# A change to a kernel

A Trainium2 kernel in raw Bass. Each change is traced through the code before it is run; then its result is given, and at the end why.

## The inputs

From the reference program:

~~~python
D_MODEL = 1024
BATCH = 1
SEQ = 512
DEPTH = 2
DEC_BATCH = 8
DEC_SEQ = 8
PAST_LEN = 2048
PAGE_SIZE = 128
HEAD_DIM = 64
N_HEADS = D_MODEL // HEAD_DIM
H_A = N_HEADS // 2
KVH_A = 2
G_A = H_A // KVH_A
H_B = N_HEADS - H_A
CMP_LEN = 32
CMP_STRIDE = 16
CMP_HIDDEN = 2 * HEAD_DIM
SEL_LEN = 64
SEL_TOP = 16
WIN_A = 512
DIL_CONFIGS = ((128, 1), (512, 4), (2048, 16))
WIN_B = 2048
D_FF = 4 * D_MODEL
BLOCK = 128
RMS_EPS = 1e-6
NEG = -1e30
FORCE = 1e9
SCALE = HEAD_DIM ** -0.5
SPLITS = (H_A * HEAD_DIM, 2 * KVH_A * HEAD_DIM, 2 * KVH_A * HEAD_DIM, 2 * KVH_A * HEAD_DIM,
          3 * H_A, H_B * HEAD_DIM, 2 * H_B * HEAD_DIM)
D_IN = sum(SPLITS)
kernel_name = 'nsa_dilated_hybrid_decode'
_drawn_inputs = setup_inputs
def setup_inputs(seed: int = 0) -> dict:
    key = jax.random.key(seed)
    ks = jax.random.split(key, 20)
    n_pages = PAST_LEN // PAGE_SIZE
    n_used = DEC_BATCH * n_pages
    n_pool = -(-(n_used * 5) // 4)
    nrm = jax.random.normal
    f32 = jnp.float32
    page_table = jax.random.permutation(ks[0], n_pool)[:n_used].reshape(DEC_BATCH, n_pages).astype(jnp.int32)
    return {
        'x_prompt': nrm(ks[1], (BATCH, SEQ, D_MODEL), f32),
        'x_sample': nrm(ks[2], (DEC_BATCH, DEC_SEQ, D_MODEL), f32),
        'cache_kv_cmp': nrm(ks[3], (DEPTH, n_pool, PAGE_SIZE, 2, KVH_A, HEAD_DIM), f32),
        'cache_kv_sel': nrm(ks[4], (DEPTH, n_pool, PAGE_SIZE, 2, KVH_A, HEAD_DIM), f32),
        'state_kv_win': nrm(ks[5], (DEPTH, DEC_BATCH, min(WIN_A, PAST_LEN), 2, KVH_A, HEAD_DIM), f32),
        'state_kv_dil': nrm(ks[6], (DEPTH, DEC_BATCH, min(WIN_B, PAST_LEN), 2, H_B, HEAD_DIM), f32),
        'page_table': page_table,
        'norm_attn': 1.0 + 0.02 * nrm(ks[7], (DEPTH, D_MODEL), f32),
        'w_in': nrm(ks[8], (DEPTH, D_MODEL, D_IN), f32) * D_MODEL ** -0.5,
        'cmp_pe': 0.1 * nrm(ks[9], (DEPTH, 2, CMP_LEN, HEAD_DIM), f32),
        'cmp_w1': nrm(ks[10], (DEPTH, 2, CMP_LEN, HEAD_DIM, CMP_HIDDEN), f32) * (CMP_LEN * HEAD_DIM) ** -0.5,
        'cmp_w2': nrm(ks[11], (DEPTH, 2, CMP_HIDDEN, HEAD_DIM), f32) * CMP_HIDDEN ** -0.5,
        'w_out': nrm(ks[12], (DEPTH, D_MODEL, D_MODEL), f32) * D_MODEL ** -0.5,
        'norm_mlp': 1.0 + 0.02 * nrm(ks[13], (DEPTH, D_MODEL), f32),
        'w_up': nrm(ks[14], (DEPTH, D_MODEL, D_FF), f32) * D_MODEL ** -0.5,
        'w_down': nrm(ks[15], (DEPTH, D_FF, D_MODEL), f32) * D_FF ** -0.5,
        'norm_final': 1.0 + 0.02 * nrm(ks[16], (D_MODEL,), f32),
    }
def setup_inputs(seed=0):
    import zlib
    import numpy as np
    out = dict(_drawn_inputs(seed))
    spreads = {}
    factors = {}
    for name, (base, spread) in spreads.items():
        noise = np.random.default_rng([zlib.crc32(name.encode()), seed]).standard_normal(out[name].shape)
        drawn = base * np.exp(spread * noise) if base else spread * noise
        out[name] = __import__('jax').numpy.asarray(drawn.astype(out[name].dtype))
    for name, factor in factors.items():
        out[name] = (out[name] * factor).astype(out[name].dtype)
    return out
~~~

## The kernel

This version passes the check below. Parts that the changes do not touch are left out, as marked.

~~~python
from contextlib import ExitStack
import concourse.bass as bass
import numpy as np
from concourse import mybir
F32 = mybir.dt.float32
I32 = mybir.dt.int32
ALU = mybir.AluOpType
ACT = mybir.ActivationFunctionType
X = mybir.AxisListType.X
ds = bass.ds
P = 128
D = 1024
KT = D // P
DEPTH = 2
SEQ = 512
NB, NS = 8, 8
ROWS_S = NB * NS
PAST = 2048
PAGE = 128
NPG = PAST // PAGE
POOL = 160
HD = 64
NT = 5
# ... lines 24 to 30 left out
WIN = 512
# ... lines 32 to 40 left out
NZ = len(Z_CHUNKS) * NT
NZT = 5 * NT
FIRST = ("ident", "mhalf", "all_ones")
STG = 4
# ... lines 45 to 49 left out
NU = len(UNITS)
U_UP, U_END = 4, NU
WS, SS = 4, 3
STEPS_A, STEPS_D = 8, 4
STEPS, ROUNDS = STEPS_A + STEPS_D, 4
AHEAD, TO_T, TO_PV = 4, 3, 4
STEPS_L = ROUNDS * STEPS
TD_PTC, TD_SD, TD_PTW, TD_PTD, TD_PTS, TD_N = 0, 1, 2, 3, 4, 6
TD_BANK = {TD_PTC: 1, TD_SD: 0, TD_PTW: 1, TD_PTD: 0, TD_PTS: 1, TD_PTS + 1: 0}
SC_KTC, SC_S, SC_NEW, SC_WIN, SC_VC, SC_IMP, SC_SEL, SC_LEAST, SC_SUM, SC_OUT, SC_N = 0, 1, 2, 3, 4, 5, 6, 8, 9, 10, 11
# ... lines 60 to 66 stand in the diff
K_NEAR = NEAR + NS
AT_NEAR, AT_FAR = P, P + K_NEAR
KEYS_D = AT_FAR + FAR
KA, KB = 4 * P + 16 * K_NEAR, 16 * FAR
BATCH_ROWS, at_ = {}, 0
for piece_, n_ in (("dilated_k", P * (KA + 2 * KB)), ("dilated_v_last", P * CH), ("dilated_v", NEAR * (ND_TILES - 1) * CH),
# ... lines 73 to 141 left out
        self.sem, self.per, self.unit = ctx.enter_context(nc.semaphore(name)), per, unit
    def at(self, i, k):
        return i * (self.per * self.unit) + (k * self.unit + 1)
def build(nc, i, o):
    ctx = ExitStack()
    with ctx:
        def sb(name, *shape, dt=F32):
            return ctx.enter_context(nc.sbuf_tensor(name, list(shape), dt))
        def load_sem(name, per):
            return Count(ctx, nc, name, per, 16)
        def ev(name, per):
            return Count(ctx, nc, name, per)
        const = {n: sb("c_" + n, *a.shape) for n, a in constants().items() if n in FIRST}
        packed, at = sb("constants", *shape_constants()["constants"].shape), 0
# ... lines 156 to 158 left out
                at += a.shape[1]
        ident, slopes = const["ident"], const["slopes"]
# ... lines 161 to 169 stand in the diff
        ncbias = sb("ncbias", P, 2)
        gate = sb("gate", P, NT, 24)
        sgate = sb("sgate", P, NB, 3)
        ktcp = sb("ktcp", P, 2, NCK_P)
        vcp = sb("vcp", 2 * NCK_P, 128)
        qd = sb("qd", P, NB, 64)
        qdb = sb("qdb", P, 4, NB, NS, 2)
# ... lines 177 to 187 left out
        def part(at, *shape, rows=slice(0, P)):
            n = int(np.prod(shape))
            v = zone[rows, at:at + n]
            if len(shape) == 1:
                return v
            names = "abcd"[:len(shape)]
            return v.rearrange(f"p ({' '.join(names)}) -> p {' '.join(names)}",
                               **dict(zip(names[1:], shape[1:])))
# ... lines 196 to 199 left out
        W = 11328
# ... lines 201 to 203 left out
        stg_at = W + 8100
# ... lines 205 to 219 left out
        he, hid = part(m, 256), part(m + 256, 2, 256)
        ktc, vc = part(m + 768, 128), part(m + 896, 128)
        s_c = part(m + 1024, 128, rows=slice(0, 64))
        ptc = part(m + 1152, 64)
        s_win = part(m + 1216, 576, rows=high)
        s_d = part(m + 2048, KEYS_D)
        d_own = part(m + 1792, 512)
        o_own = part(m + 2496, 2, P)
# ... lines 228 to 233 stand in the diff
        uT = [part(9216, KT, TOK), part(13824, KT, TOK)]
        m1_sb, m16_sb, m167_sb = part(18432, 2, HALF), part(19008, 2, HALF), part(19584, 2, HALF)
        c22_sb, c21_sb, c12_sb = part(20160, 2, HALF), part(20736, 2, HALF), part(21312, 2, HALF)
        n_at = (9216, 13824)
        xsq, xsum = [part(a, 2, 2, TOK) for a in n_at], [part(a + 4 * TOK, TOK) for a in n_at]
        scales = part(n_at[1] + 5 * TOK, NT, P)
# ... lines 240 to 246 stand in the diff
        x_ld = [load_sem(f"rows_loaded{t}", 0) for t in range(NT)]
        gain_ld, comp_ld = load_sem("gains_loaded", 0), load_sem("compression_loaded", 3)
# ... lines 249 to 251 left out
        x_tr, x_put, x_h = ev("rows_transposed", 2 * NT), ev("rows_kept", 2 * NT), ev("rows_gained", 2 * NT)
        sq, sq_pair, sq_add = ev("squares", 8), ev("squares_paired", 3), ev("squares_added", 4)
        n_sum, n_eps, n_pow = ev("norm_sums", 1), ev("norm_means", 1), ev("norm_powers", 1)
        n_rec, n_diag, n_scale = ev("norm_inverses", 1), ev("norm_diagonals", 1), ev("norm_scales", 2)
        h_rdy, w_gain = ev("gained", 16), ev("weights_gained", 16)
        z_mm = ev("z_products", NZ)
        z_stg = ev("z_staged", NZ)
        z_tr = ev("z_transposed", NZT)
        z_te = ev("z_transposed_kept", NZT)
        z_v = ev("z_values_kept", 3 * NT - 1)
        g_exp = ev("gates_exp", NT)
# ... lines 263 to 268 left out
        z_out = [load_sem(f"z_stored{s}", slot_n[s]) for s in range(STG)]
# ... lines 270 to 275 left out
        hid_p, hexp_p, hdone_p = ev("prompt_hidden", 2), ev("prompt_hidden_exp", 2), ev("prompt_hidden_done", 2)
        kvc_p, kvc_pk = ev("prompt_compressed", 2), ev("prompt_compressed_kept", 2)
        a_s, a_sb, a_e = ev("scores", STEPS_L), ev("scores_biased", 2 * STEPS_L), ev("probs", 2 * STEPS_L)
        a_w, a_n = ev("row_weights", STEPS_L), ev("probs_weighted", 2 * STEPS_L)
        a_t, a_o = ev("probs_transposed", 2 * STEPS_L), ev("outputs", STEPS_L)
        a_pt = ev("first_head_kept", STEPS_L), ev("second_head_kept", STEPS_L)
        c_s, c_b, c_e, c_w, c_n, c_t, c_k = (ev("chunk_" + n, ROUNDS) for n in (
            "scores", "scores_biased", "probs", "row_weights", "probs_weighted", "probs_transposed", "probsT_kept"))
        a_bias = ev("head_bias", 8)
        a_q, a_g = ev("pair_copies", 12), ev("pair_gates", ROUNDS)
        s_q, s_clear = ev("batch_queries", 1), ev("query_strips_cleared", 1)
        og_a, og_d = ev("sparse_pair_kept", ROUNDS), ev("dilated_pair_kept", ROUNDS)
        sel_ld, win_ld = load_sem("selected_loaded", NPG), load_sem("window_loaded", 1)
        kda_ld, kdb_ld = load_sem("dilated_ka_loaded", 2), load_sem("dilated_kb_loaded", 1)
        vd_ld = load_sem("dilated_v_loaded", 4)
# ... lines 291 to 296 stand in the diff
        s_bm = ev("selection_bias", 1)
        s_mask = ev("selection_mask", 1)
        s_gs = ev("group_sums_scaled", 1)
        s_least, s_pad = ev("half_max", 1), ev("selected_padded", 1)
        d_scaled, o_scaled = ev("dilated_out_scaled", 1), ev("sparse_out_scaled", 2)
        oa_full, od_full = ev("sparse_out", 1), ev("dilated_out", 1)
        pts_act, ptk_act = ev("selected_probs_kept", 1), ev("probsT_of_batch_kept", 5)
        kv_act = ev("chunk_keys_values_kept", 2)
# ... lines 305 to 311 stand in the diff
        m1_kept, m_taken = ev("m1_kept", NU), ev("unit_banks_taken", 6 * NU)
        x_add, acc_add, r_mul = ev("residual_added", 12 + 32), ev("blocks_added", 24), ev("blocks_scaled", 32)
        th_rdy, td_rdy = ev("h_combined", 20), ev("u_combined", 16)
        u_relu, u_sq = ev("u_relu", 16), ev("u_squared", 16)
        tail = ev("last_weights_used", 1)
        y_tr, y_kept = ev("final_transposed", 2 * NT), [ev(f"final_kept{n}", NT) for n in range(2)]
        fin_out = [load_sem(f"final_stored{n}", 1) for n in range(2)]
        win_out = load_sem("window_state_stored", 0)
        waits_taken_sp, waits_taken_act, waits_taken_pool, waits_taken_pe, waits_taken_dve = (
            ctx.enter_context(nc.semaphore(f"waits_taken_{e}")) for e in ("sp", "act", "pool", "pe", "dve"))
# ... lines 322 to 333 stand in the diff
            for c in by_engine[name]:
                eng.sem_inc(c.sem, 1)
        block = ctx.enter_context(nc.Block())
        def z_kind(n):
            return Z_CHUNKS[n // NT][0], n % NT
# ... lines 339 to 343 left out
        def load_window(eng, l, b):
            eng.dma_start(kw_sb.rearrange("p g f -> p (g f)"), of_batch("window", l, b, P)).then_inc(win_ld.sem, 16)
# ... lines 346 to 475 left out
        def _(act):
# ... lines 477 to 511 left out
            def out_rows(n, l):
                kind, t = z_kind(n)
                R, L = ROWS[t], ds(l, 1)
# ... lines 515 to 545 left out
            def project(l):
                for n in range(NZ):
                    kind, t = z_kind(n)
                    R = ROWS[t]
# ... lines 550 to 583 left out
            def prompt_hidden_exp(l):
                for s in range(2):
# ... lines 586 to 588 left out
                    nc.scalar.activation(he[:, 0:2 * NCK_P], bank[2 + s][:, 0:2 * NCK_P], ACT.Exp,
                                         scale=-1.0, bias=ncbias[:, s:s + 1]).then_inc(hexp_p.sem, 1)
            def step_probs(l, g, m):
                n, w, slot = g * STEPS + m, step_keys(m), m % 4
                for k in range(2):
                    act.wait_ge(a_sb.sem, a_sb.at(l, 2 * n + k + 1))
                    at = 2 * slot + k
                    nc.scalar.activation(
                        p_sb[:, slot, k, 0:w], p_sb[:, slot, k, 0:w], ACT.Exp, scale=-1.0,
                        bias=stat[:, 16 + at:17 + at], accum_out=stat[:, 32 + at:33 + at]).then_inc(a_e.sem, 1)
            def keep_first_head(l, g, m):
# ... lines 600 to 603 left out
                copy(p_pt[m % 2][:, 0, 0:w], bank[4][:, 0:w]).then_inc(a_pt[0].sem, 1)
            def keep_pair(l, g, q, B, done):
                act.wait_ge(a_o.sem, a_o.at(l, g * STEPS + done))
                act.sem_inc(waits_taken_act, 1)
                return copy(hT[:, ds(q, 1), 0:SEQ].rearrange("p o c -> p (o c)"), B[:])
            def prompt_steps(l, g, first, last, ends):
                for m in range(first, last):
                    if m >= TO_T and (m - TO_T < STEPS or not ends):
                        keep_first_head(l, *in_round(g, m - TO_T))
                    if m < STEPS or not ends:
                        step_probs(l, *in_round(g, m))
                    if m == 6:
                        act.wait_ge(c_b.sem, c_b.at(l, g + 1))
                        nc.scalar.activation(p_c, p_c, ACT.Exp).then_inc(c_e.sem, 1)
                    if m == 9:
                        act.wait_ge(c_t.sem, c_t.at(l, g + 1))
                        copy(p_ptc, bank[7][low, :]).then_inc(c_k.sem, 1)
# ... lines 621 to 624 left out
            for t in range(NT):
                R = ROWS[t]
# ... lines 627 to 633 left out
            act.sem_inc(h_rdy.sem, 16)
            act.dma_start(packed[:], i["constants"]).then_inc(c_ld.sem, 16)
            act.dma_start(pages[0:1, :], i["page_table"].rearrange("(o b) g -> o (b g)", o=1)).then_inc(c_ld.sem, 16)
            with act.Fori(0, DEPTH) as l:
                project(l)
                prompt_steps(l, 0, 2, AHEAD, False)
# ... lines 640 to 653 stand in the diff
                        nc.scalar.activation(scores, scores, ACT.Exp, scale=-1.0, bias=stat[rows, 23 + n:24 + n],
                                             accum_out=stat[rows, 27 + n:28 + n]).then_inc(s_exp.sem, 1)
                    act.wait_ge(kda_used.sem, kda_used.at(it, 1))
                    act.dma_start(kda[:, 0:KB], of_batch("dilated_k", l, b, P)[:, KA + KB:]).then_inc(kda_ld.sem, 16)
                    act.wait_ge(sc_full.sem, sc_full.at(it, SC_KTC + 1))
                    copy(ktc, bank[SC_BANK[SC_KTC]][:, 0:P]).then_inc(kv_act.sem, 1)
                    act.wait_ge(sc_used.sem, sc_used.at(it, U_S + 1))
# ... lines 661 to 670 left out
                    copy(ptw[0:64, 4, :], B[0:64, 256:320]).then_inc(ptk_act.sem, 1)
                    act.wait_ge(td_used.sem, td_used.at(it, 1))
                    probs(s_d, 3, slice(0, P))
                    if more:
                        act.wait_ge(td_full.sem, td_full.at(it, TD_SD + 1))
                        load_dilated_k(act, l, b + 1)
                    act.wait_ge(td_full.sem, td_full.at(it, TD_PTD + 1))
# ... lines 678 to 694 stand in the diff
                    hidden_exp(l * NB + b + 1, HID_BANK)
                batch(NB - 1, False)
                keep_m1(l, 0)
                for u, (kind, c, j) in enumerate(UNITS):
                    if u + 1 < NU and u + 1 != U_UP:
                        keep_m1(l, u + 1)
                    if kind == "up":
                        act.wait_ge(m_taken.sem, m_taken.at(l, 6 * u + 6))
# ... lines 703 to 718 left out
            for t in range(NT):
                R = ROWS[t]
                act.wait_ge(y_tr.sem, y_tr.at(0, 2 * t + 2))
                nc.scalar.activation(x_rows[0:R, t, CH:D], bank[2 * (t % 2) + 1][0:R, :], ACT.Copy,
                                     scale=stat[0:R, 8 + t:9 + t]).then_inc(y_kept[1].sem, 1)
# ... lines 724 to 732 left out
        def _(pool):
# ... lines 734 to 757 left out
            with pool.Fori(0, DEPTH) as l:
# ... lines 759 to 761 left out
                for n in range(NZ):
# ... lines 763 to 765 left out
                    if n == NZT + 1:
                        pool.wait_ge(z_te.sem, z_te.at(l, NZT))
                        pool.sem_inc(waits_taken_pool, 1)
                        pair_copy(p_q, qaT[:, 0:1, :]).then_inc(a_q.sem, 1)
                    R = ROWS[t]
                    src, at, w = {"cs": (384, 0, 128), "wg": (128, 128, 128), "vb": (0, 256, 512)}[kind]
                    if t == 4:
                        src = {"cs": 128, "wg": 0}[kind]
                    dst = vst[:, t, at:at + w] if t < 4 else vsm[:, at:at + w]
# ... lines 775 to 780 stand in the diff
                    pool.wait_ge(a_w.sem, a_w.at(l, n + 1))
                    pool.sem_inc(waits_taken_pool, 1)
                    for k in range(2):
                        p = p_sb[:, slot, k, 0:w]
                        inverse = sm[:, 2 * slot + k:2 * slot + k + 1]
                        if m < STEPS_A:
                            last = nc.gpsimd.tensor_scalar(p, p, inverse, p_gate[:, m % 4, k, 1 + m // 4:2 + m // 4],
# ... lines 788 to 792 left out
                def pair_round(g, more):
# ... lines 794 to 800 left out
                    for m in range(STEPS):
# ... lines 802 to 813 left out
                        if m == 6:
                            pool.wait_ge(c_w.sem, c_w.at(l, g + 1))
                            pool.sem_inc(waits_taken_pool, 1)
                            nc.gpsimd.tensor_tensor(
                                p_c.rearrange("p t k n -> p (t k) n"), p_c.rearrange("p t k n -> p (t k) n"),
                                sm[:, 56:64].unsqueeze(2).to_broadcast([P, 8, NCK_P]), ALU.mult).then_inc(c_n.sem, 1)
                        if m == 9 and more:
                            pool.wait_ge(a_s.sem, a_s.at(l, g * STEPS + STEPS_A))
                            pool.sem_inc(waits_taken_pool, 1)
                            pair_copy(p_q, qaT[:, ds(g + 1, 1), :]).then_inc(a_q.sem, 1)
                pool.wait_ge(g_rdy.sem, g_rdy.at(l, 3))
                pool.sem_inc(waits_taken_pool, 1)
# ... lines 826 to 831 stand in the diff
                    for a, block in ((0, 0), (0, 1), (0, 3), (1, 1), (1, 3), (2, 0)):
                        half = min(block, 1)
# ... lines 834 to 863 left out
                with pool.Fori(0, NB - 1) as b:
                    it = l * NB + b
                    selection_bias(it)
                    pool.wait_ge(sc_full.sem, sc_full.at(it, SC_SEL + 2))
                    pool.wait_ge(td_full.sem, td_full.at(it, TD_SD + 1))
                    pool.sem_inc(waits_taken_pool, 1)
                    batch_queries(b + 1)
# ... lines 871 to 876 stand in the diff
                pool.sem_inc(waits_taken_pool, 1)
# ... lines 878 to 884 left out
        def _(pe):
            begin(pe, "tensor")
            mm, tr = nc.tensor.matmul, nc.tensor.transpose
            def rows_transposes():
                for t in range(NT):
                    R = ROWS[t]
# ... lines 891 to 1016 left out
            def z_transposes(l, n):
# ... lines 1018 to 1020 left out
                R = ROWS[t]
# ... lines 1022 to 1135 left out
            def step_outputs(l, g, m):
# ... lines 1137 to 1144 left out
                for c in range(w // P):
                    for k, rows in enumerate((low, high)):
                        if m < STEPS_A:
                            at = m // 4 * P + k * HD
                            v, B, first = vst[:, c, at:at + HD], bank[6], m == 0
                        else:
                            v, B, first = p_vd[:, c, k * HD:(k + 1) * HD], bank[7], m == STEPS_A
# ... lines 1152 to 1161 left out
            def chunk_probs_transposes(l, g):
                pe.wait_ge(c_n.sem, c_n.at(l, g + 1))
                pe.sem_inc(waits_taken_pe, 1)
                for t in range(4):
                    last = tr(bank[7][low, t * P:(t + 1) * P], p_c[:, t].rearrange("p k n -> p (k n)"), ident[:])
                last.then_inc(c_t.sem, 1)
            def chunk_outputs(l, g):
# ... lines 1169 to 1183 stand in the diff
                        step_scores(l, *in_round(g, m))
                    if m == 5:
                        chunk_scores(l, g)
                    if m >= TO_T and (m - TO_T < STEPS or not ends):
                        step_transposes(l, *in_round(g, m - TO_T))
                    if ends and m == STEPS:
# ... lines 1190 to 1210 stand in the diff
            rows_transposes()
            pe.wait_ge(x_h.sem, x_h.at(0, 2 * NT))
            with pe.Fori(0, DEPTH) as l:
                project(l)
                pe.wait_ge(z_stg.sem, z_stg.at(l, NZ))
                pe.sem_inc(waits_taken_pe, 1)
# ... lines 1217 to 1226 left out
                def batch(it, more):
# ... lines 1228 to 1259 left out
                    pe.wait_ge(kv_act.sem, kv_act.at(it, 1))
                    pe.sem_inc(waits_taken_pe, 1)
                    mm(bank[SC_BANK[SC_S]][low, 0:P], q_a, ktc, start=True, stop=True).then_inc(sc_full.sem, 1)
                    B = bank[SC_BANK[SC_NEW]]
                    mm(B[high, 0:64], q_a, knw[:], start=True, stop=True, skip_group_check=True)
# ... lines 1265 to 1274 stand in the diff
                                  start=(k == 0), stop=(k == 1), skip_group_check=True)
                    last.then_inc(sc_full.sem, 1)
                    pe.wait_ge(s_gs.sem, s_gs.at(it, 1))
                    pe.sem_inc(waits_taken_pe, 1)
                    mm(bank[SC_BANK[SC_IMP]][:, 0:P], gs[:], s_c, start=True, stop=True).then_inc(sc_full.sem, 1)
                    pe.wait_ge(td_used.sem, td_used.at(it, 0))
# ... lines 1281 to 1283 left out
                    for u in range(2):
                        pe.wait_ge(sc_used.sem, sc_used.at(it, (U_S, U_WIN)[u] + 1))
                        pe.sem_inc(waits_taken_pe, 1)
                        for h, rows in enumerate((low, high)):
                            last = mm(bank[SC_BANK[SC_SEL + u]][rows, :], q_a,
                                      kvsel[:, 8 * h + 4 * u:8 * h + 4 * u + 4, 0:128], start=True, stop=True,
                                      skip_group_check=True)
# ... lines 1291 to 1298 left out
                    for c in range(5):
                        R = P if c < 4 else 64
# ... lines 1301 to 1343 left out
                    tr(B[low, 64:P], s_sel[low, PAST // 2:PAST // 2 + 64], ident[low, 0:64])
                    mm(B[:, 0:1], const["both_halves"][:], stat[:, 31:32], start=True, stop=True,
# ... lines 1346 to 1352 stand in the diff
                            pe.wait_ge(td_used.sem, td_used.at(it, 2))
                        if c == 4:
                            pe.wait_ge(pts_act.sem, pts_act.at(it, 1))
                        for h, rows in enumerate((low, high)):
                            mm(O[rows], pts[:, c, rows], kvsel[:, 8 * h + c, 128:256], start=(c == 0),
                               stop=(c == 7 and h == 1), skip_group_check=True)
                    pe.wait_ge(sc_used.sem, sc_used.at(it, U_SUM + 1))
# ... lines 1360 to 1366 stand in the diff
                    for p in range(4):
                        mm(B[:, 32 + p * NS:32 + (p + 1) * NS], d_own[:, p * P:(p + 1) * P], const["own_step"][:],
                           start=(p == 0), stop=False, skip_group_check=True)
                    for e in range(2):
                        if e:
                            pe.wait_ge(o_scaled.sem, o_scaled.at(it, 2))
                        last = mm(B[:, 0:32], o_own[:, e, :], const["own_query"][:], start=False, stop=(e == 1),
# ... lines 1374 to 1382 stand in the diff
                pe.wait_ge(og_d.sem, og_d.at(l, ROUNDS))
# ... lines 1384 to 1389 left out
            for t in range(NT):
                R = ROWS[t]
# ... lines 1392 to 1403 left out
        def _(dve):
            begin(dve, "vector")
            V = nc.vector
            class Order:
                def __init__(self, count, rnd, first=0):
                    self.sem, self.count, self.rnd, self.k, self.first = count.sem, count, rnd, 0, first
                def next(self):
                    self.k += 1
                    return self.count.at(self.rnd, self.first + self.k)
# ... lines 1413 to 1663 left out
            for t in range(NT):
                R = ROWS[t]
# ... lines 1666 to 1673 left out
            with dve.Fori(0, DEPTH) as l:
# ... lines 1675 to 1724 left out
                dve.sem_inc(waits_taken_dve, 1)
# ... lines 1726 to 1728 left out
                with dve.Fori(0, ROUNDS - 1) as g:
                    prompt_steps(l, g, AHEAD, STEPS + AHEAD, False)
# ... lines 1731 to 1747 stand in the diff
                    order = Order(ch_s, it)
                    new, put = ds(b * 64, 64), ds(b * NS + SEQ, NS)
                    def new_scores(dst, src, bias, least):
                        V.scalar_tensor_tensor(dst, src, -1.0, bias, ALU.mult, ALU.add).then_inc(order.sem, 1)
                        dve.wait_ge(order.sem, order.next())
# ... lines 1753 to 1831 left out
                    dve.wait_ge(oa_full.sem, oa_full.at(it, 1))
                    dve.sem_inc(waits_taken_dve, 1)
                    own_rows(1, bank[3][:, 0:P], sm[:, 27:28])
                    B = small(SC_OUT)
                    V.tensor_copy(hT[:, :, put], B[:, 0:64].rearrange("p (q t) -> p q t", q=8)).then_inc(sc_used.sem, 1)
                    dve.wait_ge(sc_used.sem, sc_used.at(it, U_OUT + 1))
# ... lines 1838 to 1843 stand in the diff
                    hidden_batch(l * NB + b + 1, HID_BANK)
                batch(NB - 1)
                dve.wait_ge(out_put.sem, out_put.at(l * NB + NB - 1, 1))
                for q in range(4):
                    combine_tokens(l, hT, t_h, th_rdy, 0, q)
# ... lines 1849 to 1873 left out
            for t in range(NT):
                R = ROWS[t]
# ... lines 1876 to 1878 left out
def laid_out(inputs):
    a = {n: np.asarray(v) for n, v in inputs.items()}
    put = {n: a[n] for n in ("x_prompt", "x_sample", "page_table", "w_in")}
# ... lines 1882 to 1889 left out
    def unit(kind, c, j):
# ... lines 1891 to 1894 left out
            w = w[:, c * D:(c + 1) * D, :]
# ... lines 1896 to 1903 stand in the diff
        v = v.reshape(v.shape[:-2] + (P,))
        return np.concatenate([np.swapaxes(k, -1, -2), v], -1)
    put["cache_kv_sel"] = kt_and_v(a["cache_kv_sel"])
    win = a["state_kv_win"]
    window = kt_and_v(win.reshape(DEPTH, NB, 4, P, 2, 2, HD)).transpose(0, 1, 3, 2, 4)
    put["state_kv_win"] = win.reshape(DEPTH, NB, WIN, 256)
    dil = a["state_kv_dil"]
    put["state_kv_dil"] = dil.reshape(DEPTH, NB, PAST, D)
    last = dil[:, :, PAST - P:]
# ... lines 1913 to 1943 left out
~~~

## The check

Each version is built for the chip and then run in the instruction-level simulator with its race detector on. The run must end, and the outputs must be finite and agree with the reference within bounds. A version can fail by a data race, a semaphore race, a deadlock, NaN or inf, wrong values, a read of memory that it has not written, or a refusal by the build. The simulator fills memory that was never written with NaN and refuses most reads of bytes that still belong to an earlier tile.

## Change 1, to the kernel above

~~~diff
--- before.py
+++ after.py
@@ -60,7 +60,7 @@
 SC_BANK = {SC_KTC: 2, SC_S: 4, SC_NEW: 2, SC_WIN: 5, SC_IMP: 3, SC_SEL: 4, SC_SEL + 1: 5, SC_VC: 7, SC_LEAST: 2, SC_SUM: 2,
            SC_OUT: 6}
 U_S, U_NEW, U_WIN, U_IMP, U_SEL, U_LEAST, U_SUM, U_OUT, U_N = 0, 1, 2, 3, 4, 6, 7, 8, 9
-HID_BANK, FIRST_HID = (4, 5), (2, 3)
+HID_BANK, FIRST_HID = (4, 5, 7), (2, 3, 1)
 EX_CMP, EX_WIN, EX_DIL, EX_SEL = 1, 2, 3, 4
 ND_TILES, ND_A = 13, 5
 NEAR, FAR = 96, 96
@@ -161,9 +161,10 @@
         xT = sb("xT", P, KT, TOK)
         hT = sb("hT", P, KT, TOK)
         gains = sb("gains", P, 2 * DEPTH + 1, KT)
-        w1_combos = sb("w1", P, SS * 3 * 4 * P)
-        w1 = w1_combos[:, 0:2 * 16 * 128].rearrange("p (s i h) -> p s i h", s=2, i=16)
-        combos = w1_combos[:].rearrange("p (s b k c) -> p s b k c", s=SS, b=3, k=4)
+        w1_combos = sb("w1", P, 3 * 2 * 8 * P)
+        w1 = w1_combos[:, 0:2 * 16 * P].rearrange("p (s i h) -> p s i h", s=2, i=16)
+        w1_sum = w1_combos[:, 2 * 16 * P:].rearrange("p (s i h) -> p s i h", s=2, i=8)
+        combos = w1_combos[:, 0:SS * 3 * 4 * P].rearrange("p (s b k c) -> p s b k c", s=SS, b=3, k=4)
         w2 = sb("w2", P, 2, HD)
         pe_in = sb("pe_in", P, 2, 16)
         cbias = sb("cbias", P, 2)
@@ -228,6 +229,15 @@
         kw_sb = part(stg_at, 4, 256)
         ptw = part(stg_at + 1024, 5, 64)
         ptd = part(stg_at + 1344, 3, P)
+        at_sums = 6656 + KA + KB
+        second = part(at_sums, 2, 2, 65)
+        summed = part(at_sums + 260, 2, 2, P)
+        hes = [he, part(stg_at + 1728, 256)]
+        assert at_sums + 772 <= W and stg_at + 1984 <= 21900
+        def by_page(v):
+            return v.rearrange("p k (g m) -> p k g m", m=4)
+        def by_head(v):
+            return v.rearrange("p (g k m) -> p k g m", k=2, m=4)
         gb, gm = part(m + 2496, 192, rows=low), part(m + 2048, 192)
         x_rows = part(0, NT, D)
         t_h, t_d = part(0, 4, 4, HALF), part(4608, 4, 4, HALF)
@@ -240,7 +250,7 @@
         assert W + 4760 <= m and m + 2752 <= stg_at and stg_at + 2048 <= 21900
         wunit = ring[:].rearrange("p r f -> p (r f)").rearrange("p (s b k c) -> p s b k c", s=WS, b=4, k=4)
         raw = ring[:, 0, :]
-        rawt = raw.rearrange("p (g s k i n) -> p g s k i n", g=NPG, s=2, k=2, i=8)
+        rawt = raw.rearrange("p (g s i e x) -> p g s i e x", g=NPG, s=2, i=8, e=2)
         kvsel = ring[:, 1, :].rearrange("p (g f) -> p g f", g=NPG)
         bank = [ctx.enter_context(nc.psum_tensor(f"bank{n}", [P, 512], F32)) for n in range(8)]
         first_ld, c_ld = load_sem("first_constants_loaded", 0), load_sem("constants_loaded", 0)
@@ -291,6 +301,9 @@
         kd_new = ev("dilated_new_keys", 1)
         td_full, td_used = ev("bank01_full", TD_N), ev("bank01_used", 2)
         sc_full, sc_used = ev("small_banks_full", SC_N), ev("small_banks_used", U_N)
+        w1_add = ev("compress_weights_added", 1)
+        h_second, h_first, raw_sum = ev("second_half_products", 2), ev("first_half_products", 2), ev("raw_pairs_added", 2)
+        h_pad, h_kept, h_sum = ev("second_half_padded", 1), ev("second_half_kept", 1), ev("hidden_summed", 2)
         h_full, s_hexp, h_done = ev("hidden_full", 2), ev("hidden_exp", 2), ev("hidden_done", 2)
         s_exp = ev("sample_probs", 4)
         s_max = ev("sample_max", 2)
@@ -305,7 +318,7 @@
         out_put = ev("sample_out_kept", 1)
         win_pv = ev("window_out", 1)
         kda_used = ev("dilated_ka_used", 1)
-        ch_h = ev("vector_order_hidden", 4)
+        ch_h = ev("vector_order_hidden", 6)
         ch_l, ch_a, ch_s = ev("vector_order_layer", CH_L), ev("vector_order_prompt", CH_A), ev("vector_order_batch", CH_S)
         s_comb = ev("weights_combined", 4 * NU)
         ma_full, mb_full, mc_full = ev("bank_a_full", 2 * NU), ev("bank_b_full", 3 * NU), ev("bank_c_full", 2 * NU)
@@ -322,12 +335,12 @@
         by_engine = {
             "sync": [first_ld, *x_ld, gain_ld, comp_ld, *w_ld, *u_ld, copies, raw_p, raw_ld, sel_ld,
                      win_ld, kda_ld, kdb_ld, vd_ld, win_out],
-            "scalar": [c_ld, x_put, sq, h_rdy, w_gain, m1_kept, z_stg, g_exp, hexp_p, a_e, a_pt[0], c_e, c_k, og_a, og_d, s_hexp, s_exp, pts_act, ptk_act, kv_act, u_relu, u_sq, y_kept[1], *z_out, *fin_out],
-            "gpsimd": [n_pow, z_v, s_bm, s_comb, a_q, a_g, a_n, c_n, s_q, s_clear, s_pad, kd_new],
+            "scalar": [c_ld, x_put, sq, h_rdy, w_gain, m1_kept, z_stg, g_exp, hexp_p, a_e, a_pt[0], c_e, c_k, og_a, og_d, h_kept, s_hexp, s_exp, pts_act, ptk_act, kv_act, u_relu, u_sq, y_kept[1], *z_out, *fin_out],
+            "gpsimd": [n_pow, z_v, s_bm, s_comb, a_q, a_g, a_n, c_n, s_q, s_clear, s_pad, kd_new, w1_add, raw_sum],
             "tensor": [x_tr, n_sum, n_scale, z_mm, z_tr, sg_mm, ct_p, hid_p, kvc_p, a_s, a_t, a_o, c_s, c_t, td_full,
-                       h_full, sc_full, oa_full, od_full, ma_full, mb_full, mc_full, tail, y_tr, win_pv, kda_used],
+                       h_second, h_first, h_full, sc_full, oa_full, od_full, ma_full, mb_full, mc_full, tail, y_tr, win_pv, kda_used],
             "vector": [cleared, x_h, sq_pair, sq_add, n_eps, n_rec, n_diag, z_te, g_rdy, sg_rdy, pb_rdy, xt_p, hdone_p, kvc_pk, a_sb, a_w, a_pt[1], c_b, c_w, a_bias,
-                       td_used, sc_used, s_max, s_mask, s_gs, h_done, s_least, d_scaled, o_scaled, out_put, ch_l, ch_a, ch_s, ch_h, m_taken, x_add, acc_add, r_mul, th_rdy, td_rdy,
+                       td_used, sc_used, s_max, s_mask, s_gs, h_pad, h_sum, h_done, s_least, d_scaled, o_scaled, out_put, ch_l, ch_a, ch_s, ch_h, m_taken, x_add, acc_add, r_mul, th_rdy, td_rdy,
                        y_kept[0]],
         }
         def begin(eng, name):
@@ -640,14 +653,17 @@
                 with act.Fori(0, ROUNDS - 1) as g:
                     prompt_steps(l, g, AHEAD, STEPS + AHEAD, False)
                 prompt_steps(l, ROUNDS - 1, AHEAD, STEPS + AHEAD, True)
-                def hidden_exp(it, at):
+                def hidden_exp(it, at, between=None):
+                    act.wait_ge(h_second.sem, h_second.at(it, 2))
                     for s in range(2):
-                        act.wait_ge(h_full.sem, h_full.at(it, s + 1))
-                        act.wait_ge(h_done.sem, h_done.at(it, s))
-                        nc.scalar.activation(
-                            he.rearrange("p (k n) -> p k n", k=2),
-                            bank[at[s]][:, 0:258].rearrange("p (k n) -> p k n", k=2)[:, :, 1:129],
-                            ACT.Exp, scale=-1.0, bias=ncbias[:, s:s + 1]).then_inc(s_hexp.sem, 1)
+                        last = copy(by_page(second[:, s, :, 0:64]), by_head(bank[at[0]][:, s * P:(s + 1) * P]))
+                    last.then_inc(h_kept.sem, 1)
+                    for s in range(2):
+                        act.wait_ge(h_sum.sem, h_sum.at(it, s + 1))
+                        nc.scalar.activation(hes[s].rearrange("p (k n) -> p k n", k=2), summed[:, s], ACT.Exp, scale=-1.0,
+                                             bias=ncbias[:, s:s + 1]).then_inc(s_hexp.sem, 1)
+                        if s == 0 and between is not None:
+                            between()
                 def batch(b, more):
                     it = l * NB + b
                     def probs(scores, n, rows):
@@ -678,17 +694,18 @@
                     B = bank[TD_BANK[TD_PTD]]
                     for e, R in enumerate((P, K_NEAR, FAR)):
                         copy(ptd[0:R, e, :], B[0:R, e * P:(e + 1) * P]).then_inc(ptk_act.sem, 1)
+                    if more:
+                        act.wait_ge(win_pv.sem, win_pv.at(it, 1))
+                        load_window(act, l, b + 1)
                     act.wait_ge(s_pad.sem, s_pad.at(it, 1))
                     act.wait_ge(s_max.sem, s_max.at(it, 2))
                     probs(s_sel, 4, slice(0, P))
                     act.wait_ge(td_full.sem, td_full.at(it, TD_PTS + 2))
                     copy(pts[:, 4:8, :].rearrange("p c r -> p (c r)"), bank[TD_BANK[TD_PTS + 1]][:]).then_inc(pts_act.sem, 1)
                     if more:
-                        act.wait_ge(win_pv.sem, win_pv.at(it, 1))
                         act.wait_ge(od_full.sem, od_full.at(it, 1))
                         load_dilated_v(act, l, b + 1)
                         load_last_v(act, l, b + 1)
-                        load_window(act, l, b + 1)
                 hidden_exp(l * NB, FIRST_HID)
                 with act.Fori(0, NB - 1) as b:
                     batch(b, True)
@@ -775,6 +792,10 @@
                     pool.wait_ge(z_stg.sem, z_stg.at(l, n + 1))
                     pool.sem_inc(waits_taken_pool, 1)
                     nc.gpsimd.tensor_copy(dst, stg[0:R, n % STG, src:src + w]).then_inc(z_v.sem, 1)
+                    if n == 3 * NT - 1:
+                        pool.wait_ge(comp_ld.sem, comp_ld.at(l, 3))
+                        pool.sem_inc(waits_taken_pool, 1)
+                        nc.gpsimd.tensor_tensor(w1_sum, w1[:, :, 0:8, :], w1[:, :, 8:16, :], ALU.add).then_inc(w1_add.sem, 1)
                 pool.wait_ge(c_ld.sem, c_ld.at(0, 2))
                 def weigh(g, m):
                     n, w, slot = g * STEPS + m, step_keys(m), m % 4
@@ -826,6 +847,13 @@
                 with pool.Fori(0, ROUNDS - 1) as g:
                     pair_round(g, True)
                 pair_round(ROUNDS - 1, False)
+                def add_pairs(it):
+                    for s in range(2):
+                        pool.wait_ge(h_second.sem, h_second.at(it, s + 1))
+                        pool.sem_inc(waits_taken_pool, 1)
+                        nc.gpsimd.tensor_tensor(rawt[:, :, s, :, 0, :], rawt[:, :, s, :, 0, :], rawt[:, :, s, :, 1, :],
+                                                ALU.add).then_inc(raw_sum.sem, 1)
+                add_pairs(l * NB)
                 pool.wait_ge(og_d.sem, og_d.at(l, ROUNDS))
                 pool.sem_inc(waits_taken_pool, 1)
                 def batch_queries(b):
@@ -871,6 +899,8 @@
                     pool.wait_ge(s_exp.sem, s_exp.at(it, EX_SEL))
                     pool.sem_inc(waits_taken_pool, 1)
                     pad(it + 1)
+                    pool.wait_ge(s_pad.sem, s_pad.at(it + 1, 1))
+                    add_pairs(it + 1)
                     new_keys(it + 1, b + 1)
                 selection_bias(l * NB + NB - 1)
                 pool.wait_ge(h_full.sem, h_full.at(l * NB + NB - 1, 2))
@@ -1169,15 +1199,28 @@
                 pe.wait_ge(c_k.sem, c_k.at(l, g + 1))
                 pe.sem_inc(waits_taken_pe, 1)
                 mm(bank[6][:], vcp[:], p_ptc, start=False, stop=True, skip_group_check=True)
-            def compress(s, lo, hi, at):
-                out = bank[at][:, 0:258].rearrange("p (k n) -> p k n", k=2)
-                for j in range(lo, hi):
-                    first = 1 if j < 8 else 0
-                    for k in range(2):
-                        last = mm(out[:, k, first:first + P], w1[:, s, j, :], rawt[:, :, s, k, j % 8, :],
-                                  start=(j == 0 and k == 0), stop=(j == 15 and k == 1), skip_group_check=True)
-                if hi == 16:
-                    last.then_inc(h_full.sem, 1)
+            def second_of_even(s, at):
+                out = bank[at[0]][:, s * P:(s + 1) * P]
+                for j in range(8):
+                    last = mm(out, w1[:, s, 8 + j, :], rawt[:, :, s, j, 0, :], start=(s == 0 and j == 0), stop=(j == 7),
+                              skip_group_check=True)
+                last.then_inc(h_second.sem, 1)
+            def first_of_odd(s, at):
+                out = bank[at[1]][:, s * P:(s + 1) * P]
+                for j in range(8):
+                    last = mm(out, w1[:, s, j, :], rawt[:, :, s, j, 1, :], start=(s == 0 and j == 0), stop=(j == 7),
+                              skip_group_check=True)
+                last.then_inc(h_first.sem, 1)
+            def both_of_sum(it, s, at):
+                out = bank[at[2 * s]][:, 2 * P:3 * P]
+                if s == 0:
+                    pe.wait_ge(h_kept.sem, h_kept.at(it, 1))
+                pe.wait_ge(raw_sum.sem, raw_sum.at(it, s + 1))
+                pe.sem_inc(waits_taken_pe, 1)
+                for j in range(8):
+                    last = mm(out, w1_sum[:, s, j, :], rawt[:, :, s, j, 0, :], start=(s == 1 and j == 0), stop=(j == 7),
+                              skip_group_check=True)
+                last.then_inc(h_full.sem, 1)
             def prompt_steps(l, g, first, last, ends):
                 for m in range(first, last):
                     if m < STEPS or not ends:
@@ -1190,21 +1233,22 @@
                         pe.wait_ge(a_sb.sem, a_sb.at(l, 2 * STEPS_L))
                         pe.wait_ge(raw_ld.sem, raw_ld.at(l * NB, NPG))
                         pe.sem_inc(waits_taken_pe, 1)
-                        compress(0, 0, 4, FIRST_HID[0])
+                        second_of_even(0, FIRST_HID)
                     if ends and m == STEPS + 1:
-                        compress(0, 8, 12, FIRST_HID[0])
+                        first_of_odd(0, FIRST_HID)
                     if ends and m == STEPS + 2:
-                        compress(1, 0, 4, FIRST_HID[1])
+                        pe.wait_ge(w1_add.sem, w1_add.at(l, 1))
+                        both_of_sum(l * NB, 0, FIRST_HID)
                     if m == 9:
                         chunk_probs_transposes(l, g)
                     if m >= TO_PV:
                         step_outputs(l, g, m - TO_PV)
                     if ends and m == STEPS:
-                        compress(0, 4, 8, FIRST_HID[0])
+                        second_of_even(1, FIRST_HID)
                     if ends and m == STEPS + 1:
-                        compress(0, 12, 16, FIRST_HID[0])
+                        first_of_odd(1, FIRST_HID)
                     if ends and m == STEPS + 2:
-                        compress(1, 4, 8, FIRST_HID[1])
+                        both_of_sum(l * NB, 1, FIRST_HID)
                     if m == 10:
                         chunk_outputs(l, g)
             pe.wait_ge(first_ld.sem, first_ld.at(0, len(FIRST)))
@@ -1265,10 +1309,12 @@
                     mm(B[low, 64:128], q_a, kns[:], start=True, stop=True, skip_group_check=True).then_inc(
                         sc_full.sem, 1)
                     pe.wait_ge(win_ld.sem, win_ld.at(it, 1))
-                    pe.wait_ge(h_done.sem, h_done.at(it, 2))
+                    pe.wait_ge(h_sum.sem, h_sum.at(it, 2))
                     pe.sem_inc(waits_taken_pe, 1)
                     mm(bank[SC_BANK[SC_WIN]][high, :], q_a, kw_sb[:, :, 0:128], start=True, stop=True).then_inc(
                         sc_full.sem, 1)
+                    pe.wait_ge(h_done.sem, h_done.at(it, 2))
+                    pe.sem_inc(waits_taken_pe, 1)
                     B = bank[SC_BANK[SC_VC]]
                     for k in range(2):
                         last = mm(B[:, k * HD:(k + 1) * HD], hid[:, 1, k * P:(k + 1) * P], w2[:, 1, :],
@@ -1346,7 +1392,7 @@
                        skip_group_check=True).then_inc(sc_full.sem, 1)
                     if more:
                         pe.wait_ge(raw_ld.sem, raw_ld.at(it + 1, NPG))
-                        compress(0, 0, 3, HID_BANK[0])
+                        second_of_even(0, HID_BANK)
                     O = bank[3][:, 0:P]
                     for c in range(8):
                         if c == 0:
@@ -1360,7 +1406,8 @@
                     pe.sem_inc(waits_taken_pe, 1)
                     mm(O[low], ptsn, vsm[:, 0:128], start=False, stop=True, skip_group_check=True).then_inc(oa_full.sem, 1)
                     if more:
-                        compress(0, 3, 11, HID_BANK[0])
+                        second_of_even(1, HID_BANK)
+                        first_of_odd(0, HID_BANK)
                     B = bank[SC_BANK[SC_OUT]]
                     pe.wait_ge(d_scaled.sem, d_scaled.at(it, 1))
                     pe.wait_ge(o_scaled.sem, o_scaled.at(it, 1))
@@ -1374,9 +1421,9 @@
                                   skip_group_check=True)
                     last.then_inc(sc_full.sem, 1)
                     if more:
-                        compress(0, 11, 16, HID_BANK[0])
-                        compress(1, 0, 16, HID_BANK[1])
-                compress(1, 8, 16, FIRST_HID[1])
+                        first_of_odd(1, HID_BANK)
+                        both_of_sum(it + 1, 0, HID_BANK)
+                        both_of_sum(it + 1, 1, HID_BANK)
                 with pe.Fori(0, NB - 1) as b:
                     batch(l * NB + b, True)
                 batch(l * NB + NB - 1, False)
@@ -1731,17 +1778,39 @@
                 prompt_steps(l, ROUNDS - 1, AHEAD, STEPS + AHEAD, True)
                 def hidden_batch(it, at):
                     horder = Order(ch_h, it)
-                    for s in range(2):
+                    def odd_sums(s):
+                        y = summed[:, s].rearrange("p k (g m e) -> p k g m e", m=4, e=2)
+                        first = by_head(bank[at[1]][:, s * P:(s + 1) * P])
+                        V.tensor_tensor(y[:, :, :, :, 0], first, by_page(second[:, s, :, 0:64]), ALU.add).then_inc(horder.sem, 1)
+                        V.tensor_tensor(y[:, :, :, :, 1], first, by_page(second[:, s, :, 1:65]), ALU.add)
+                    def even_sums(s):
+                        y = summed[:, s].rearrange("p k (g m e) -> p k g m e", m=4, e=2)[:, :, :, :, 0]
+                        dve.wait_ge(h_full.sem, h_full.at(it, s + 1))
+                        dve.wait_ge(horder.sem, horder.next())
+                        dve.sem_inc(waits_taken_dve, 1)
+                        V.tensor_tensor(y, by_head(bank[at[2 * s]][:, 2 * P:3 * P]), y, ALU.subtract).then_inc(h_sum.sem, 1)
+                    def inverse(s):
                         dve.wait_ge(s_hexp.sem, s_hexp.at(it, s + 1))
-                        V.tensor_scalar(he, he, 1.0, None, ALU.add).then_inc(horder.sem, 1)
+                        V.tensor_scalar(hes[s], hes[s], 1.0, None, ALU.add).then_inc(horder.sem, 1)
                         dve.wait_ge(horder.sem, horder.next())
-                        V.reciprocal(he, he).then_inc(horder.sem, 1)
+                        V.reciprocal(hes[s], hes[s]).then_inc(horder.sem, 1)
                         dve.wait_ge(horder.sem, horder.next())
+                    def keep(s):
                         V.scalar_tensor_tensor(
-                            hid[:, s, :].rearrange("p (k n) -> p k n", k=2),
-                            bank[at[s]][:, 0:258].rearrange("p (k n) -> p k n", k=2)[:, :, 1:129], cbias[:, s:s + 1],
-                            he.rearrange("p (k n) -> p k n", k=2), ALU.add, ALU.mult).then_inc(h_done.sem, 1)
-                    if horder.k != 4:
+                            hid[:, s, :].rearrange("p (k n) -> p k n", k=2), summed[:, s], cbias[:, s:s + 1],
+                            hes[s].rearrange("p (k n) -> p k n", k=2), ALU.add, ALU.mult).then_inc(h_done.sem, 1)
+                    dve.wait_ge(h_kept.sem, h_kept.at(it, 1))
+                    dve.wait_ge(h_first.sem, h_first.at(it, 2))
+                    dve.sem_inc(waits_taken_dve, 1)
+                    odd_sums(0)
+                    even_sums(0)
+                    odd_sums(1)
+                    inverse(0)
+                    even_sums(1)
+                    keep(0)
+                    inverse(1)
+                    keep(1)
+                    if horder.k != 6:
                         raise ValueError(horder.k)
                 def batch(b):
                     it = l * NB + b
@@ -1838,6 +1907,11 @@
                     dve.sem_inc(out_put.sem, 1)
                     if order.k != CH_S or lay.k != CH_L:
                         raise ValueError((order.k, lay.k))
+                dve.wait_ge(og_d.sem, og_d.at(l, ROUNDS))
+                dve.sem_inc(waits_taken_dve, 1)
+                V.memset(second[:, :, :, 64:65].rearrange("p s k o -> p (s k) o"), 0.0).then_inc(h_pad.sem, 1)
+                dve.wait_ge(h_pad.sem, h_pad.at(l, 1))
+                dve.sem_inc(waits_taken_dve, 1)
                 hidden_batch(l * NB, FIRST_HID)
                 with dve.Fori(0, NB - 1) as b:
                     batch(b)
@@ -1896,8 +1970,8 @@
         w = w.reshape(DEPTH, 2, 4, P, 2, 4, P)[:, :, :, :, :, j]
         return w.transpose(0, 3, 4, 1, 2, 5).reshape(DEPTH, P, 4 * 4 * P)
     put["w_units"] = np.stack([unit(*u) for u in UNITS], 1)
-    put["cache_kv_cmp"] = a["cache_kv_cmp"].reshape(DEPTH, POOL, 8, 8, 2, 2, 2, HD).transpose(
-        0, 1, 4, 7, 5, 6, 3, 2).reshape(DEPTH, POOL, P, 256)
+    put["cache_kv_cmp"] = a["cache_kv_cmp"].reshape(DEPTH, POOL, 4, 2, 8, 2, 2, 2, HD).transpose(
+        0, 1, 5, 8, 6, 4, 3, 7, 2).reshape(DEPTH, POOL, P, 256)
     def kt_and_v(rows):
         k, v = rows[..., 0, :, :], rows[..., 1, :, :]
         k = k.reshape(k.shape[:-2] + (P,))
~~~

### Trace

1. The hunks, in the diff's order:
 - `HID_BANK` becomes (4, 5, 7) and `FIRST_HID` becomes (2, 3, 1).
 - `w1_combos` is 6144 elements wide, with `w1` at 0:4096 and `w1_sum` at 4096:6144. `combos` keeps 4608.
 - New zone parts: `second` [2,2,65], `summed` [2,2,128], and a second `he` in `hes`. Views `by_page` and `by_head` are added.
 - `rawt` is viewed as g s i e x.
 - New counts: `w1_add`, `h_second`, `h_first`, `raw_sum`, `h_pad`, `h_kept`, `h_sum`. `ch_h` goes from 4 to 6. The engine lists follow.
 - Scalar: `hidden_exp` first copies `second`, then takes exponentials of `summed`. `load_window` moves earlier.
 - Pool: `w1_sum` and `add_pairs`.
 - Tensor: `compress` is replaced by `second_of_even`, `first_of_odd` and `both_of_sum`. All three are called inside `prompt_steps` and again in `batch`. The WIN wait becomes `h_sum`, with `h_done` after it.
 - Vector: a pad memset, and `hidden_batch` with sums, inverses and keeps.
 - Host: `cache_kv_cmp` has a new axis order.

2. Arithmetic. The old column 1+n held F(n)+S(n+1), with F using w1 0..7 and S using 8..15. The new odd output is F·odd + S·next even, and the even one is (F+S)·(even+odd) − F·odd − S·even. `odd_sums` writes F·odd+S·even into slot 0, and `even_sums` subtracts that from the product. Output 127 uses `second` column 64, which is the memset zero. The algebra holds.

3. Layout. The page reshape gives m4, e2, i8, pos2, s2, k2, hd. The transpose (5,8,6,4,3,7,2) gives rows pos·hd and columns s,i,e,k,m, which is 2·8·2·2·4 = 256. `rawt` has 16·2·8·2·8 = 4096 elements, and its x is (k m). `by_head` splits 128 columns into g16 k2 m4. The chunk index g·8+m·2+e matches `y`, so values agree.

4. PSUM flags. `second_of_even(0)` starts bank 4 (or bank 2 for the first batch). Its s=1 half and `both_of_sum(0)` use columns 128:256 and 256:384 of that bank with start=False. Their bits were cleared by that start, so they overwrite. Bank 7 (or bank 1) gets its own start at s=1, j=0. By the Trainium skill's PSUM page, a start clears a whole bank over the written quadrants, and none of the other printed starts falls between these.

5. Operands. Each Vector `tensor_tensor` in `odd_sums` and `even_sums` has one PSUM input and one SBUF input. Pool touches only SBUF. The Pool view `rawt[:, :, s, :, 0, :]` has three free dims (16, 8, 8). Nothing here is illegal in kind.

6. Vector order in `hidden_batch`. Increments: `odd_sums(0)` 1, `odd_sums(1)` 2, `inverse(0)`'s add 3, its reciprocal 4, `inverse(1)` 5 and 6. Waits: `even_sums(0)` 1, then `inverse(0)` after its add takes `next()` = 2. That value is met by `odd_sums(1)`, not by the add, whose increment is 3. So `V.reciprocal(hes[0], hes[0])` reads what `V.tensor_scalar(hes[0], ...)` wrote with no wait on it. The Trainium skill's Vector page says a same-engine read after write is not safe without a semaphore. The total is still 6, so the `horder.k != 6` check says nothing. After that, the reciprocal is followed by a wait for 3, `even_sums(1)` waits for 4, and `inverse(1)` waits for 5 and 6. This is a data race if the code is reached.

7. Is `hidden_batch` reached? Take the last prompt round, l=0, g=3, ends=True, m from 4 to 15, on the tensor engine.
 - m=12: `second_of_even(0)` and `second_of_even(1)`; outputs of step 8.
 - m=13: `first_of_odd` for both halves; outputs of step 9.
 - m=14: transposes of step 11, the `w1_add` wait, then `both_of_sum(0)`, which begins with `pe.wait_ge(h_kept.sem, h_kept.at(it, 1))`, that is value 2.
 - Only after that come `step_outputs` of step 10 (still m=14) and step 11 (m=15).

8. Who raises `h_kept`? Only the scalar engine does, in `hidden_exp`: `last.then_inc(h_kept.sem, 1)`. Its first call is `hidden_exp(l * NB, FIRST_HID)`, after `prompt_steps(l, ROUNDS - 1, AHEAD, STEPS + AHEAD, True)` is finished. `begin` puts the count at 1, so 2 needs that real increment.

9. Does the scalar engine finish its `prompt_steps` first? `og_d` ("dilated_pair_kept", ROUNDS per layer) is in the scalar list. It counts `keep_pair` copies, and these begin with `act.wait_ge(a_o.sem, a_o.at(l, g * STEPS + done))`. The calls are in left-out lines 621 to 624, but their place can be bounded. Between the last `prompt_steps` and `hidden_exp(l * NB, FIRST_HID)` the printed scalar code has only definitions. After it come the batches, before which the tensor engine waits for `og_d.at(l, ROUNDS)`. So the fourth `og_d` copy lies before `hidden_exp`.

10. What does that copy need? Bank 7 accumulates steps 8 to 11 of the round (`first = m == STEPS_A` starts it). A complete dilated pair needs the outputs of step 11, hence `a_o` for step 12 of 12, `a_o.at(0, 48)` = 49. With steps 10 and 11 not issued, `a_o` stands at 47. The scalar queue holds at `keep_pair`, `hidden_exp` is never issued, and `h_kept` stays 1.

11. Could another path break the cycle? The engine's stream is in order, so the wait at m=14 blocks steps 10 and 11. The old `compress` pieces at those places waited only for `a_sb` and `raw_ld`, never for a scalar step after the prompt. `raw_sum` itself would arrive: `add_pairs(l * NB)` needs only `h_second`, and `pair_round` for steps up to 11 needs scores already issued. So the only blocked edge is `h_kept`. The Vector engine also waits for `og_d.at(l, ROUNDS)` before its pad memset, so it stops too.

12. Batch paths, briefly. In `batch`, `both_of_sum(it + 1, 0, ...)` comes after the last SC_OUT product. The scalar engine's last `od_full` need is met before it, so no similar cycle shows. `load_window` moved up waits on `win_pv`, which keeps its own wait. WIN in bank 5 waits for `h_sum` 2, after both reads of bank 5.

13. Weighing. The race of step 6 lies in code behind the stall of steps 7 to 11, which happens in layer 0 on every schedule. The main unseen part is the exact `keep_pair` call, and its place is forced by the surrounding lines. The forecast is a hang: tensor waits for `h_kept`, scalar waits for the last outputs. The missing order in `inverse(0)` ranks second, as a data race if the hang did not occur.

Verdict before the run: it deadlocks (chance of passing: 4 in 100).

### Result

The version deadlocked.

~~~text
DeadlockException: Deadlock detected!
simulate(): machine quiescent with 5 timeline(s) still parked — deadlock:
  Core 0: ACT waits for PE, PE waits for ACT.
  The program has branches, so an instruction said to be still to come may never run.
  Core 0: ACT is stuck at I-4153 (EventSemaphore, just before kernel.py:621): outputs (Sem160) is 47 and must be >= 49. PE I-7338 (Matmult, kernel.py:1182) adds 1 on each pass of its loop, and PE is stuck in that loop at I-14926; 23 more instructions would add to it.
  Core 0: PE is stuck at I-14926 (FusedRegOps, just before kernel.py:1221): second_half_kept (Sem192) is 1 and must be >= 2. ACT I-4163 (TensorCopy, kernel.py:659) would add 1, but comes 4 instructions after I-4153, where ACT is stuck; 1 more instruction would add to it.
  Core 0: DVE is stuck at I-11899 (EventSemaphore, just before kernel.py:1912): dilated_pair_kept (Sem176) is 4 and must be >= 5. ACT I-4001 (TensorCopy, kernel.py:621) adds 1 on each pass of its loop, and ACT is stuck in that loop at I-4153; 1 more instruction would add to it.
  Core 0: PL is stuck at I-5623 (EventSemaphore, just before kernel.py:886): dilated_pair_kept (Sem176) is 4 and must be >= 5. ACT I-4001 (TensorCopy, kernel.py:621) adds 1 on each pass of its loop, and ACT is stuck in that loop at I-4153; 1 more instruction would add to it.
  ... the rest is left out
~~~

## Trying a fix

Steps 7 to 11 found it: PE at 2 needs `second_half_kept`, while ACT needs `outputs` at 49 and sees 47. With `h_kept` raised where it is, in `hidden_exp`, the first batch's `both_of_sum` calls must follow the last `step_outputs`. Step 6's uncovered add in `inverse(0)` needs its own count too.

~~~diff
--- before.py
+++ after.py
@@ -1237,7 +1237,4 @@
                     if ends and m == STEPS + 1:
                         first_of_odd(0, FIRST_HID)
-                    if ends and m == STEPS + 2:
-                        pe.wait_ge(w1_add.sem, w1_add.at(l, 1))
-                        both_of_sum(l * NB, 0, FIRST_HID)
                     if m == 9:
                         chunk_probs_transposes(l, g)
@@ -1248,6 +1245,4 @@
                     if ends and m == STEPS + 1:
                         first_of_odd(1, FIRST_HID)
-                    if ends and m == STEPS + 2:
-                        both_of_sum(l * NB, 1, FIRST_HID)
                     if m == 10:
                         chunk_outputs(l, g)
@@ -1425,4 +1420,7 @@
                         both_of_sum(it + 1, 0, HID_BANK)
                         both_of_sum(it + 1, 1, HID_BANK)
+                pe.wait_ge(w1_add.sem, w1_add.at(l, 1))
+                both_of_sum(l * NB, 0, FIRST_HID)
+                both_of_sum(l * NB, 1, FIRST_HID)
                 with pe.Fori(0, NB - 1) as b:
                     batch(l * NB + b, True)
@@ -1805,6 +1803,6 @@
                     odd_sums(0)
                     even_sums(0)
+                    inverse(0)
                     odd_sums(1)
-                    inverse(0)
                     even_sums(1)
                     keep(0)
~~~

All step outputs are now issued before PE waits for `h_kept`, so ACT can keep the last pair and copy `second`. In `hidden_batch` the increments and waits pair as 1, then 2 and 3, then 4, then 5 and 6, and the total stays 6. The order of starts in banks 2 and 1 is unchanged. The risk is a fault behind the hang: zone parts overlapping live data, or reuse of banks 5 and 7 guarded in left-out lines. Chance of passing: 72 in 100.

The patched version passed the check.

The pass confirms that the cycle is gone; the patched version was not run on a chip. "needs its own count too" is wrong: the add already raised `horder`, and only its wait named the wrong increment. The reordering closes that by the recount, though no run tested it alone. The patch gives up placing the first batch's summed products among the last prompt outputs, and `odd_sums(1)` ahead of `inverse(0)`.

## Why change 1 failed

Each engine runs its own stream in order, and a wait blocks whatever stands behind it. The Trainium skill's page on debugging hangs names unsatisfiable semaphore waits as a cause, so a chip would hang too (not run). For `horder`, a wait for a count that is reached without the add's increment does not cover the add. Before the change, every `horder` wait directly followed the increment that it asked for.

The trace in hindsight. The verdict before the run was right. Steps 7, 8 and 10 decided it.

Step 9 is false in "before which the tensor engine waits": the printed `pe.wait_ge(og_d.sem, og_d.at(l, ROUNDS))` stands after the tensor batches. The `og_d` waits that stand ahead of the batches in the printed code are Pool's and Vector's. The conclusion survives, because the message puts the missing copy inside the blocked scalar stretch.

Step 9 also rested on the left-out `keep_pair` calls, and step 12 on left-out `od_full` lines. The message settles the doubt of step 11: Pool stopped at the `og_d` wait that follows `add_pairs`.

Step 6's second fault recounts correctly, but no run reported it, since the hang came first. The patched version lacks it: `inverse(0)` now runs before `odd_sums(1)`, so its waits name its own two increments.

To carry over. When new waits are put between existing instructions of an in-order engine, find the instruction that raises each count and check that nothing ahead of it on its own engine needs, directly or through other engines, work issued after the new wait. When calls that share a running order counter are interleaved, recount which increment each wait gets, since a check of the total does not show a swap.
